# A change to a kernel

A Trainium2 kernel in Tile. Each change is traced through the code before it is run; then its result is given, and at the end why.

## The inputs

From the reference program:

~~~python
D_MODEL = 1024
BATCH = 1
SEQ = 512
DEPTH = 2
ROPE_THETA = 500000.0
EPS = 1e-6
NEG = -1e30
Q_BLOCK = 128
GROUP_WIDTH = D_MODEL // 4
D_MIX = 4 * GROUP_WIDTH
MLA_HEADS = 4
MLA_NOPE = 64
MLA_ROPE = 32
MLA_QK = MLA_NOPE + MLA_ROPE
MLA_V = GROUP_WIDTH // MLA_HEADS
MLA_Q_RANK = 256
MLA_KV_RANK = 128
CONV_WIDTH = 3
SG_CHUNK = 128
SG_GROUPS = 4
SG_GDIM = GROUP_WIDTH // SG_GROUPS
MOBA_HEADS = 4
MOBA_HD = GROUP_WIDTH // MOBA_HEADS
MOBA_ROT = MOBA_HD // 4
MOBA_BLOCK = 256
MOBA_TOPK = 3
SPLIT_SIZES = (
    MLA_Q_RANK, MLA_KV_RANK, MLA_ROPE, GROUP_WIDTH,
    GROUP_WIDTH, GROUP_WIDTH, GROUP_WIDTH, GROUP_WIDTH,
    GROUP_WIDTH, GROUP_WIDTH, GROUP_WIDTH,
    GROUP_WIDTH, GROUP_WIDTH, GROUP_WIDTH, GROUP_WIDTH,
)
D_IN = 3488
kernel_name = "hybrid_parallel_mla_conv_sgmlp_moba"
_drawn_inputs = setup_inputs
def setup_inputs(seed: int = 0) -> dict:
    key = jax.random.key(seed)
    ks = jax.random.split(key, 24)
    L, D, GW = DEPTH, D_MODEL, GROUP_WIDTH
    f32 = jnp.float32
    def nrm(k, shape, scale):
        return jax.random.normal(k, shape, f32) * scale
    def gain(k, shape):
        return 1.0 + 0.05 * jax.random.normal(k, shape, f32)
    x = jax.random.normal(ks[0], (BATCH, SEQ, D), f32)
    offset = jax.random.randint(ks[1], (BATCH, 1), 0, 4096, dtype=jnp.int32)
    positions = (offset + jnp.arange(SEQ, dtype=jnp.int32)[None, :]).astype(jnp.int32)
    return {
        "x": x,
        "positions": positions,
        "norm_g": gain(ks[2], (L, D)),
        "w_in": nrm(ks[3], (L, D, D_IN), D ** -0.5),
        "mla_q_norm_g": gain(ks[4], (L, MLA_Q_RANK)),
        "mla_w_uq": nrm(ks[5], (L, MLA_Q_RANK, MLA_HEADS * MLA_QK), MLA_Q_RANK ** -0.5),
        "mla_kv_norm_g": gain(ks[6], (L, MLA_KV_RANK)),
        "mla_w_ukv": nrm(ks[7], (L, MLA_KV_RANK, MLA_HEADS * (MLA_NOPE + MLA_V)), MLA_KV_RANK ** -0.5),
        "mla_q_g": gain(ks[8], (L, MLA_QK)),
        "mla_k_nope_g": gain(ks[9], (L, MLA_NOPE)),
        "mla_k_rope_g": gain(ks[10], (L, MLA_ROPE)),
        "conv_w": nrm(ks[11], (L, CONV_WIDTH, GW), CONV_WIDTH ** -0.5),
        "sg_ln_g": gain(ks[12], (L, GW)),
        "sg_ln_b": nrm(ks[13], (L, GW), 0.02),
        "sg_w": nrm(ks[14], (L, SG_GROUPS, SG_CHUNK, SG_CHUNK), SG_CHUNK ** -0.5),
        "sg_b": 1.0 + nrm(ks[15], (L, SG_GROUPS, SG_CHUNK), 0.1),
        "moba_q_g": gain(ks[16], (L, MOBA_HD)),
        "moba_k_g": gain(ks[17], (L, MOBA_HD)),
        "w_out": nrm(ks[18], (L, D_MIX, D), D_MIX ** -0.5),
    }
def setup_inputs(seed=0):
    import zlib
    import numpy as np
    out = dict(_drawn_inputs(seed))
    spreads = {}
    factors = {'mla_q_norm_g': 8.0,
     'mla_kv_norm_g': 8.0,
     'mla_q_g': 8.0,
     'mla_k_nope_g': 8.0,
     'mla_k_rope_g': 8.0,
     'sg_ln_g': 4.139,
     'sg_ln_b': 8.0,
     'moba_q_g': 8.0,
     'moba_k_g': 8.0}
    for name, (base, spread) in spreads.items():
        noise = np.random.default_rng([zlib.crc32(name.encode()), seed]).standard_normal(out[name].shape)
        drawn = base * np.exp(spread * noise) if base else spread * noise
        out[name] = __import__('jax').numpy.asarray(drawn.astype(out[name].dtype))
    for name, factor in factors.items():
        out[name] = (out[name] * factor).astype(out[name].dtype)
    return out
~~~

## The kernel

This version passes the check below. Parts that the changes do not touch are left out, as marked.

~~~python
from contextlib import ExitStack
import heapq
import math
import concourse.bass as bass
import concourse.tile as tile
from concourse import mybir
from concourse.masks import make_identity
from concourse._compat import with_exitstack
F32 = mybir.dt.float32
F32R = mybir.dt.float32r
I32 = mybir.dt.int32
AF = mybir.ActivationFunctionType
ALU = mybir.AluOpType
AX = mybir.AxisListType
P = 128
S = 512
NT = S // P
D = 1024
KT = D // P
DEPTH = 2
D_IN = 3488
GW = 256
EPS = 1e-6
BIG = 1e30
THETA = 500000.0
TWO_PI = 6.283185307179586
NRAW, NW, NT2 = 2, 6, 9
WSLACK = 0.0
AHEAD = 4
NWARM, NWARM2 = 3, 1
ROPET, MIXT = 7000.0, 23000.0
ROPEB, ROPEV = 400.0, 200.0
EARLY = ('sq0', 'sq1', 'sq2')
YORDER, YCUT = (2, 3, 0, 1, 4, 6, 5, 7), 6
WORDER = (1, 0, 2, 3)
TAIL = ((0, 256), (256, 512))
C_CQ, C_KV, C_GA, C_CH, C_CB, C_CC, C_GB = 0, 256, 416, 672, 928, 1184, 1440
C_SU, C_SV, C_GC, C_MQ, C_MK, C_MV, C_GD = 1696, 1952, 2208, 2464, 2720, 2976, 3232
def dram(ap, offset, pattern):
    return bass.AP(tensor=ap.tensor, offset=ap.offset + offset, ap=pattern)
def split_const(v, bits):
    e = math.floor(math.log2(abs(v))) + 1
    q = 2.0 ** (e - bits)
    a = round(v / q) * q
    return a, v - a
class Event:
    def __init__(self):
        self.t, self.waiters = None, []
class Order:
    def __init__(self):
        self.now = 0.0
        self.clk = {"A": 0.0, "V": 0.0, "G": 0.0, "D": 0.0}
        self.heap, self.seq = [], 0
        self.slots = {}
    def spawn(self, gen, due=None, prio=0):
        heapq.heappush(self.heap, (self.now if due is None else due, prio, self.seq, gen))
        self.seq += 1
    def set(self, ev, t):
        ev.t = t
        for prio, gen in ev.waiters:
            self.spawn(gen, self.now, prio)
        ev.waiters = []
    def resume(self, prio, gen):
        try:
            w = next(gen)
        except StopIteration:
            return
        if isinstance(w, Event):
            if w.t is None:
                w.waiters.append((prio, gen))
            else:
                self.spawn(gen, self.now, prio)
        else:
            self.spawn(gen, w, prio)
    def run(self):
        while self.heap:
            due = [x for x in self.heap if x[0] <= self.now]
            if not due:
                self.now = self.heap[0][0]
                continue
            x = min(due, key=lambda y: (y[1], y[0], y[2]))
            self.heap.remove(x)
            heapq.heapify(self.heap)
            self.resume(x[1], x[3])
class Slots:
    def __init__(self, order, n, make):
        self.o, self.make, self.free = order, make, [0.0] * n
        self.ev = []
    def get(self, ch, *a):
        if self.free:
            self.free.sort()
            t = self.free.pop(0)
        else:
            e = Event()
            self.ev.append(e)
            yield e
            t = e.slot
        ch.t = max(ch.t, t)
        return self.make(*a)
    def put(self, ch):
        if self.ev:
            e = self.ev.pop(0)
            e.slot = ch.t
            self.o.set(e, self.o.now)
        else:
            self.free.append(ch.t)
LAT, PELAT, SLACK, PEMARGIN = 130.0, 220.0, 300.0, 80.0
def free_size(ap):
    n = 1
    for d in ap.shape[1:]:
        n *= d
    return n
class Chain:
    def __init__(self, o, t=None):
        self.o = o
        self.t = o.now if t is None else t
        self.pe_t = None
    def _emit(self, e, cost, f, a, k):
        while self.t > self.o.now + SLACK:
            yield self.t - SLACK
        self.o.clk[e] = max(self.o.clk[e], self.t, self.o.now) + cost
        self.t = self.o.clk[e] + LAT
        f(*a, **k)
    def act(self, f, *a, **k):
        extra = sum(1 for x in ("accum_out", "scale", "bias") if x in k and not isinstance(k[x], float))
        return self._emit("A", 93 + 0.834 * free_size(a[1]) + 93 * extra, f, a, k)
    def dve(self, f, *a, **k):
        src = k["in0"] if "in0" in k else a[1]
        ptr = 61 if "scalar" in k and not isinstance(k["scalar"], float) else 0
        return self._emit("V", 68 + ptr + 1.047 * free_size(src), f, a, k)
    def dve_fast(self, f, *a, **k):
        return self._emit("V", 130 + 0.525 * free_size(a[0]), f, a, k)
    def pool(self, f, *a, **k):
        return self._emit("G", 160 + 2.1 * free_size(a[0]), f, a, k)
    def pow(self, f, *a, **k):
        return self._emit("G", 300 + 165 * free_size(a[0]), f, a, k)
    def pe(self, cost, f, *a, **k):
        if self.t != self.pe_t:
            while self.t + PEMARGIN > self.o.now:
                yield self.t + PEMARGIN
        self.o.now += cost
        self.t = self.pe_t = self.o.now + PELAT
        f(*a, **k)
    def wait(self, ev):
        while ev.t is None:
            yield ev
        self.t = max(self.t, ev.t)
def cost(n):
    return max(n / 2.4, 107.0) + 2.0
@with_exitstack
def hybrid_trunk(ctx: ExitStack, tc: tile.TileContext, x, positions, norm_g, w_c, w_f, w_t, w_o, mla_q_norm_g,
# ... lines 152 to 154 left out
    V, A, G, PE = nc.vector, nc.scalar, nc.gpsimd, nc.tensor
    cst = ctx.enter_context(tc.tile_pool(name="cst", bufs=1))
    lay = ctx.enter_context(tc.tile_pool(name="lay", bufs=1))
    big = ctx.enter_context(tc.tile_pool(name="big", bufs=1))
    rawp = ctx.enter_context(tc.tile_pool(name="rawp", bufs=NRAW))
    wsp = ctx.enter_context(tc.tile_pool(name="wsp", bufs=NW))
    t2p = ctx.enter_context(tc.tile_pool(name="t2p", bufs=NT2))
    wk = ctx.enter_context(tc.tile_pool(name="wk", bufs=1))
    v4p = ctx.enter_context(tc.tile_pool(name="v4p", bufs=4))
    tkp = ctx.enter_context(tc.tile_pool(name="tkp", bufs=2))
    pp = ctx.enter_context(tc.tile_pool(name="pp", bufs=1))
    sm = ctx.enter_context(tc.tile_pool(name="sm", bufs=6))
    ps = ctx.enter_context(tc.tile_pool(name="ps", bufs=1, space=bass.MemoryType.PSUM))
    dr = ctx.enter_context(tc.tile_pool(name="dr", bufs=1, space=bass.MemoryType.DRAM))
    ctx.enter_context(tc.manual_schedule())
    o = Order()
    def psum_slots(tag, n):
        return Slots(o, n, lambda name: ps.tile([P, S], F32, tag=tag, bufs=n, name=name))
    accS, trS, sS = psum_slots("acc", 3), psum_slots("tr", 2), psum_slots("s", 3)
    t2S = Slots(o, NT2, lambda name, dt=F32: t2p.tile([P, S], dt, tag="t2", name=name))
    v4S = Slots(o, 4, lambda name, shape, dt: v4p.tile(shape, dt, tag="v4", name=name))
    ydS = Slots(o, 2, lambda name, shape, dt: big.tile(shape, dt, tag="yd", bufs=2, name=name))
    tkS = Slots(o, 2, lambda name, d: tkp.tile([P, NT, 4, d], F32, tag="tk", name=name))
    hS = Slots(o, 2, lambda name: wk.tile([P, D], F32, tag="h", bufs=2, name=name))
    yaS = Slots(o, 1, lambda name: wk.tile([P, S], F32, tag="ya", name=name))
    obS = Slots(o, 1, lambda name: wk.tile([P, S], F32, tag="ob", name=name))
    zzS = Slots(o, 1, lambda name: wk.tile([P, S + 2], F32, tag="zz", name=name))
    vnS = Slots(o, 1, lambda name: wk.tile([P, GW], F32, tag="vn", name=name))
    rbS = Slots(o, 1, lambda name: wk.tile([P, 2, 64], F32, tag="rb", name=name))
    def p_slots(tag, n, dt):
        return Slots(o, 1, lambda name: pp.tile([P, n], dt, tag=tag, name=name))
# ... lines 186 to 188 left out
    rawS = Slots(o, NRAW, lambda name: rawp.tile([P, 1024], F32, tag="raw", name=f"raw_{name}"))
    wS = Slots(o, NW, lambda name: (wsp.tile([P, 1024], F32R, tag="whi", name=f"whi_{name}"),
                                    wsp.tile([P, 1024], F32R, tag="wlo", name=f"wlo_{name}")))
    def split2(ch, hi, lo, src):
        yield from ch.act(A.activation, hi, src, AF.Copy)
        yield from ch.dve(V.tensor_tensor, lo, src, hi.bitcast(F32), op=ALU.subtract)
    def mm3(ch, n, dst, sh, sl, mh, ml, first, last):
        c = cost(n)
        yield from ch.pe(c, PE.matmul, dst, sh, mh, start=first, stop=False)
        yield from ch.pe(c, PE.matmul, dst, sh, ml, start=False, stop=False)
        yield from ch.pe(c, PE.matmul, dst, sl, mh, start=False, stop=last)
    def dma(ch, nbytes, dst, src):
        o.clk["D"] = max(o.clk["D"], ch.t) + nbytes / 360.0
        nc.sync.dma_start(dst, src)
        ch.t = o.clk["D"] + 2000.0
    x1d = dr.tile([S, D], F32, name="x1d")
    class Unit:
        def __init__(self, src, a, b, name):
            self.src, self.a, self.b, self.name = src, a, b, name
            self.loaded, self.ready, self.wanted = Event(), Event(), False
            self.slots = eS if name[:-2] in EARLY else wS
        def view(self):
            n = self.a * self.b
            return (self.hi[:, :n].rearrange("p (a b) -> p a b", a=self.a),
                    self.lo[:, :n].rearrange("p (a b) -> p a b", a=self.a))
    units, order = {}, []
    early = []
    def early_make(name):
        i = early.pop(0)
        return tuple(y[:, 2 * i:2 * i + 2, :].rearrange("p k n -> p (k n)") for y in (yTh, yTl))
    eS = Slots(o, 0, early_make)
    def early_put(ch):
        early[:] = [0, 1, 2]
        for _ in range(3):
            eS.put(ch)
    def add_unit(*a):
        u = Unit(*a)
        units[u.name] = u
        u.idx = len(order)
        order.append(u)
    FEATS = ["ga0", "ga1", "ch0", "ch1", "cb0", "cb1", "cc0", "cc1", "gb0", "gb1", "su0", "su1",
             "gc0", "gc1", "gd0", "gd1"]
    TOKS = {"sq": ("sv", "mq"), "kv": ("mk", "mv")}
    SEQ = ["sq", "ga0", "ga1", "kv", "su0", "gc0", "ch0", "cc0", "gd0", "gd1",
# ... lines 233 to 283 left out
    def unit(ch, name):
        u = units[name]
        for v in order[u.idx:u.idx + AHEAD]:
            v.wanted = True
        yield from ch.wait(u.ready)
        return u.view()
    LOAD_HOOKS = {}
    def shared(slots, n):
        left = [n]
        def put(ch):
            left[0] -= 1
            if left[0] == 0:
                slots.put(ch)
        return put
    nhalf = cst.tile([P, 16], F32, name="nhalf")
    G.memset(nhalf, -0.5)
    ident = cst.tile([P, P], F32, name="ident")
    make_identity(nc, ident)
    maskb = cst.tile([P, S], F32, name="maskb")
    cosT = cst.tile([P, NT, 16], F32, name="cosT")
    sinT = cst.tile([P, NT, 16], F32, name="sinT")
    hTh = big.tile([P, KT, S], F32R, name="hTh")
    hTl = big.tile([P, KT, S], F32R, name="hTl")
    yTh = big.tile([P, KT - 2, S], F32R, name="yTh")
    yTl = big.tile([P, KT - 2, S], F32R, name="yTl")
    G.memset(maskb, 0.0)
    G.affine_select(out=maskb[:, 384:512], in_=maskb[:, 384:512], pattern=[[-1, P]], base=0,
                    channel_multiplier=1, compare_op=ALU.is_ge, fill=BIG)
    junk = cst.tile([P, GW], F32, name="junk")
    posi = cst.tile([P, NT], I32, name="posi")
    posf = cst.tile([P, NT], F32, name="posf")
    inv = cst.tile([P, 16], F32, name="inv")
# ... lines 316 to 320 left out
        ch = Chain(o)
        sc = yield from t2S.get(ch, "rope_scratch")
        def carve(i):
            return sc[:, i * 64:(i + 1) * 64].rearrange("p (t i) -> p t i", t=NT)
# ... lines 325 to 327 left out
        def free_engine():
            while True:
                if ch.t > o.now + SLACK:
                    yield ch.t - SLACK
                if o.clk["V"] <= o.now + ROPEV:
                    return True
                if o.clk["G"] <= o.now + SLACK:
                    return False
                yield o.now + 60.0
        def dv(f, *a, **k):
            if (yield from free_engine()):
                yield from ch.dve(getattr(V, f), *a, **k)
            else:
                yield from ch.pool(getattr(G, f), *a, **k)
        def stt(out, in0, c, in1, op0, op1):
            if (yield from free_engine()):
                yield from ch.dve(V.scalar_tensor_tensor, out, in0=in0, scalar=c, in1=in1, op0=op0, op1=op1)
            else:
                yield from ch.pool(G.tensor_scalar, tmp, in0, c, None, op0=op0)
                yield from dv("tensor_tensor", out, tmp, in1, op=op1)
# ... lines 348 to 378 left out
    def bcast(src, offset, n, name):
        tl = lay.tile([P, n], F32, tag=name, name=name)
        nc.sync.dma_start(tl, dram(src, offset, [[0, P], [1, n]]))
        return tl
    class Layer:
        pass
    def load_norm_gain(L):
        ch = Chain(o)
        L.ng = []
        for c in (0, 512):
            g = yield from t2S.get(ch, f"ng{c}_{L.l}")
            dma(ch, P * 2048, g, dram(norm_g, L.l * D + c, [[0, P], [1, 512]]))
            L.ng.append(g)
        o.set(L.ng_ev, ch.t)
    def load_params(L):
        l = L.l
        L.cg = lay.tile([P, 384], F32, tag="cg_b", name="cg_b")
        nc.sync.dma_start(L.cg[:, 0:256], dram(mla_q_norm_g, l * 256, [[0, P], [1, 256]]))
        nc.sync.dma_start(L.cg[:, 256:384], dram(mla_kv_norm_g, l * 128, [[0, P], [1, 128]]))
        L.gq = bcast(mla_q_g, l * 96, 96, "gq_b")
        L.gk = bcast(mla_k_nope_g, l * 64, 64, "gk_b")
        L.gr = bcast(mla_k_rope_g, l * 32, 32, "gr_b")
        L.lg = bcast(sg_ln_g, l * GW, GW, "lg_b")
        L.lb = bcast(sg_ln_b, l * GW, GW, "lb_b")
        L.dq = bcast(moba_q_g, l * 64, 64, "dq_b")
        L.dk = bcast(moba_k_g, l * 64, 64, "dk_b")
        L.sgb = lay.tile([P, 4], F32, tag="sgb", name="sgb")
        nc.sync.dma_start(L.sgb, dram(sg_b, l * 512, [[1, P], [P, 4]]))
        L.cw = lay.tile([P, 2, 3], F32, tag="cw", name="cw")
        for j in range(3):
            nc.sync.dma_start(L.cw[:, :, j], dram(conv_w, (l * 3 + j) * GW, [[1, P], [P, 2]]))
        L.par_t = o.now + 4000.0
        L.ssq = lay.tile([P, NT, 3], F32, tag="ssq", name="ssq")
        L.krt = lay.tile([P, NT, 32], F32, tag="krt", name="krt")
        def scale():
            ch = Chain(o, L.par_t)
            yield from ch.pool(G.tensor_scalar, L.gq, L.gq, -(96 ** -0.5), None, op0=ALU.mult)
            yield from ch.pool(G.tensor_scalar, L.dq, L.dq, -0.125, None, op0=ALU.mult)
        o.spawn(scale(), None if L.l else MIXT, 2)
    layers = []
    for l in range(DEPTH):
        L = Layer()
        L.l = l
        L.ng_ev = Event()
        L.hT = [[Event(), Event()] for _ in range(NT)]
        L.xss = [cst.tile([P, 4], F32, name=f"xss{t}_{l}") for t in range(NT)]
        L.qd = [Event() for _ in range(NT)]
        L.kd = [Event() for _ in range(NT)]
        L.stat = [Event() for _ in range(NT)]
        L.Vt, L.Mt, L.gates, L.gate_ev, L.MD = {}, {}, {}, {}, {}
        L.md_ev = {n: [Event() for _ in range(NT)] for n in ("mq", "mk", "mv")}
        L.vt_ev = [Event() for _ in range(NT)]
        L.y = [Event() for _ in range(KT)]
        L.xr = [Event() for _ in range(NT)]
        L.vn_ev = [Event() for _ in range(NT)]
        L.u, L.u_ev, L.b, L.b_ev = {}, {}, {}, {}
        L.mix_ev, L.mla_ev, L.QK_ev = Event(), Event(), Event()
        L.x = [None] * NT
        for n in ("ga0", "ga1", "gd0", "gd1"):
            L.gate_ev[n] = Event()
        for j in range(2):
            L.u_ev[j] = Event()
            L.b_ev[j] = [Event() for _ in range(3)]
        layers.append(L)
    def pow_rstd(ch, dst, src, n):
        return ch.pow(G.tensor_tensor, dst, src, nhalf[:, :n], op=ALU.pow)
    def square_half(ch, L, t, c, junk, xx):
        yield from ch.act(A.activation, junk, xx[:, c * 512:(c + 1) * 512], AF.Square, scale=D ** -0.5,
                          accum_out=L.xss[t][:, c:c + 1])
    def pre_norm(L, t, xx, t0, release):
        ch = Chain(o, t0)
        s1 = L.xss[t]
        yield from ch.pool(G.tensor_scalar, s1[:, 2:3], s1[:, 0:1], s1[:, 1:2], EPS, op0=ALU.add, op1=ALU.add)
        yield from pow_rstd(ch, s1[:, 3:4], s1[:, 2:3], 1)
        yield from ch.wait(L.ng_ev)
        h = yield from hS.get(ch, f"h{t}_{L.l}")
# ... lines 455 to 462 left out
        if t == NT - 1:
            for _ in range(2):
                (t2S if L.l else sS).put(ch)
        def half(c):
            c2 = Chain(o, tps[c])
            tp = yield from trS.get(c2, f"hT{t}_{c}_{L.l}")
            for k in range(4):
                kt = c * 4 + k
                yield from c2.pe(109.0, PE.transpose, tp[:, k * P:(k + 1) * P], h[:, kt * P:(kt + 1) * P], ident)
            hput(c2)
            yield from split2(c2, hTh[:, c * 4:c * 4 + 4, t * P:(t + 1) * P],
                              hTl[:, c * 4:c * 4 + 4, t * P:(t + 1) * P], tp.rearrange("p (k n) -> p k n", k=4))
            trS.put(c2)
            o.set(L.hT[t][c], c2.t)
        for c in range(2):
            o.spawn(half(c))
    def rope(ch, x1, x2, cb, sb, nh, nd, name):
        tab = yield from rbS.get(ch, f"rb{name}")
        n = nh * nd
        ta = tab[:, 0, :n].rearrange("p (h d) -> p h d", h=nh)
        tb = tab[:, 1, :n].rearrange("p (h d) -> p h d", h=nh)
        on_dve = o.clk["V"] + ROPEB < max(o.clk["G"], ch.t)
        for out_, in0, in1, op in ((ta, x2, sb, ALU.mult), (tb, x1, sb, ALU.mult), (x1, x1, cb, ALU.mult),
                                   (x2, x2, cb, ALU.mult), (x1, x1, ta, ALU.subtract), (x2, x2, tb, ALU.add)):
            if on_dve:
                yield from ch.dve(V.tensor_tensor, out_, in0, in1, op=op)
            else:
                yield from ch.pool(G.tensor_tensor, out_, in0, in1, op=op)
        rbS.put(ch)
    def low_stats(L, t, a, t0, done):
        ch = Chain(o, t0)
        ssq, krt = L.ssq, L.krt
        ct = L.ct[t]
        for i, (c0, c1) in enumerate(((384, 416), (256, 384), (0, 256))):
            yield from ch.act(A.activation, junk[:, :c1 - c0], a[:, c0:c1], AF.Square,
                              accum_out=ssq[:, t, 2 - i:3 - i])
        yield from ch.act(A.activation, krt[:, t, :], a[:, 384:416], AF.Copy)
        done(ch)
        m = sm.tile([P, 8], F32, tag="ms", name=f"ms{t}_{L.l}")
        yield from ch.dve(V.tensor_scalar, m[:, 0:1], ssq[:, t, 1:2], 1.0 / 128, EPS, op0=ALU.mult, op1=ALU.add)
        yield from ch.dve(V.tensor_scalar, m[:, 1:2], ssq[:, t, 2:3], 1.0 / 32, EPS, op0=ALU.mult, op1=ALU.add)
        yield from ch.dve(V.tensor_scalar, m[:, 2:3], ssq[:, t, 0:1], EPS / 256, EPS * EPS, op0=ALU.mult,
                          op1=ALU.add)
        yield from ch.dve(V.tensor_scalar, m[:, 3:4], ssq[:, t, 1:2], EPS / 128, EPS * EPS, op0=ALU.mult,
                          op1=ALU.add)
        yield from pow_rstd(ch, m[:, 4:6], m[:, 0:2], 2)
        L.ms[t] = m
        o.set(L.stat[t], ch.t)
        yield from ch.dve(V.scalar_tensor_tensor, krt[:, t, :], in0=krt[:, t, :], scalar=m[:, 5:6], in1=L.gr,
                          op0=ALU.mult, op1=ALU.mult)
        L.kr_left -= 1
# ... lines 514 to 516 left out
        yield from rope(ch, krt[:, :, 0:16], krt[:, :, 16:32], cosT, sinT, 4, 16, f"k{L.l}")
        yield from ch.wait(L.QK_ev)
        yield from ch.pool(G.tensor_copy, L.K[:, :, :, 64:96], krt.unsqueeze(2).to_broadcast([P, NT, 4, 32]))
        o.set(L.kr_ev, ch.t)
    def low_chain(L, t, a, t0):
        ch = Chain(o, max(t0, L.par_t))
        l = L.l
        done = shared(accS, 2)
        ct = yield from t2S.get(ch, f"ct{t}_{l}")
        L.ct[t] = ct
        o.spawn(low_stats(L, t, a, t0, done))
# ... lines 528 to 530 left out
        for k in range(3):
            yield from ch.pe(109.0, PE.transpose, tp[:, k * P:(k + 1) * P], ct[:, k * P:(k + 1) * P], ident)
        t2S.put(ch)
        c_h = yield from t2S.get(ch, f"cTh{t}_{l}", F32R)
        c_l = yield from t2S.get(ch, f"cTl{t}_{l}", F32R)
        yield from split2(ch, c_h[:, :384], c_l[:, :384], tp[:, :384])
        trS.put(ch)
# ... lines 538 to 545 left out
        yield from mm3(ch, 512, kv_ps, c_h[:, 256:384], c_l[:, 256:384], uk_h[:, 0, :], uk_l[:, 0, :], True, True)
        t2S.put(ch)
        t2S.put(ch)
        L.up_left -= 1
        if L.up_left == 0:
# ... lines 551 to 553 left out
    def q_chain(L, t, q_ps, t0):
        ch = Chain(o, t0)
        l = L.l
        if t == 0:
            L.Q = yield from tkS.get(ch, f"Q{l}", 96)
            L.K = yield from tkS.get(ch, f"K{l}", 96)
            o.set(L.QK_ev, ch.t)
        yield from ch.wait(L.QK_ev)
        Q = L.Q
        m = sm.tile([P, 8], F32, tag="m", name=f"mq{t}_{l}")
        qv = q_ps[:, :384].rearrange("p (h d) -> p h d", h=4)
        yield from ch.act(A.activation, Q[:, t], qv, AF.Copy)
        sS.put(ch)
        for h in range(4):
            yield from ch.act(A.activation, junk[:, :96], Q[:, t, h, :], AF.Square, accum_out=m[:, h:h + 1])
        yield from ch.wait(L.stat[t])
        ms = L.ms[t]
        yield from ch.dve(V.tensor_scalar, m[:, 0:4], m[:, 0:4], 1.0 / 96, ms[:, 2:3], op0=ALU.mult, op1=ALU.add)
        yield from pow_rstd(ch, m[:, 4:8], m[:, 0:4], 4)
        for h in range(4):
            yield from ch.dve(V.scalar_tensor_tensor, Q[:, t, h, :], in0=Q[:, t, h, :], scalar=m[:, 4 + h:5 + h],
                              in1=L.gq, op0=ALU.mult, op1=ALU.mult)
        yield from ch.wait(rope_ev)
        cb = cosT[:, t, :].unsqueeze(1).to_broadcast([P, 4, 16])
        sb = sinT[:, t, :].unsqueeze(1).to_broadcast([P, 4, 16])
        yield from rope(ch, Q[:, t, :, 64:80], Q[:, t, :, 80:96], cb, sb, 4, 16, f"q{t}{l}")
        o.set(L.qd[t], ch.t)
    def kv_chain(L, t, kv_ps, t0):
        ch = Chain(o, t0)
        l = L.l
        yield from ch.wait(L.QK_ev)
        K = L.K
        if t % 2 == 0:
            L.Vt[t // 2] = yield from v4S.get(ch, f"Vt{t}_{l}", [P, 2, 4, P], F32R)
            o.set(L.vt_ev[t // 2], ch.t)
        kv4 = kv_ps.rearrange("p (h d) -> p h d", h=4)
        m = sm.tile([P, 8], F32, tag="mk", name=f"mk{t}_{l}")
        yield from ch.act(A.activation, K[:, t, :, 0:64], kv4[:, :, 0:64], AF.Copy)
        tk = ch.t
        yield from ch.wait(L.stat[t])
        yield from ch.wait(L.vt_ev[t // 2])
        ms = L.ms[t]
        vt = L.Vt[t // 2][:, t % 2]
        v_in = kv4[:, :, 64:128]
        yield from ch.act(A.activation, vt[:, :, 0:64], v_in, AF.Copy, scale=ms[:, 4:5])
        yield from ch.dve(V.scalar_tensor_tensor, vt[:, :, 64:128], in0=v_in, scalar=ms[:, 4:5],
                          in1=vt[:, :, 0:64].bitcast(F32), op0=ALU.mult, op1=ALU.subtract)
        sS.put(ch)
        tv = ch.t
        ch = Chain(o, max(tk, L.stat[t].t))
        for h in range(4):
            yield from ch.act(A.activation, junk[:, :64], K[:, t, h, 0:64], AF.Square, accum_out=m[:, h:h + 1])
        yield from ch.dve(V.tensor_scalar, m[:, 0:4], m[:, 0:4], 1.0 / 64, ms[:, 3:4], op0=ALU.mult, op1=ALU.add)
        yield from pow_rstd(ch, m[:, 4:8], m[:, 0:4], 4)
        for h in range(4):
            yield from ch.dve(V.scalar_tensor_tensor, K[:, t, h, 0:64], in0=K[:, t, h, 0:64],
                              scalar=m[:, 4 + h:5 + h], in1=L.gk, op0=ALU.mult, op1=ALU.mult)
        o.set(L.kd[t], max(ch.t, tv))
    def sv_chain(L, t, a, t0, put):
        ch = Chain(o, t0)
        l = L.l
        if t == 0:
            L.vn = [(yield from v4S.get(ch, f"vnh{l}", [P, NT, GW], F32R)),
                    (yield from v4S.get(ch, f"vnl{l}", [P, NT, GW], F32R))]
            o.set(L.vn_alloc, ch.t)
        yield from ch.wait(L.vn_alloc)
        st = sm.tile([P, 6], F32, tag="bst", name=f"bst{t}_{l}")
        mv = sm.tile([P, 3], F32, tag="bmv", name=f"bmv{t}_{l}")
        yield from ch._emit("V", 340, V.bn_stats, (), dict(out=st, in_=a[:, 0:256]))
        yield from ch._emit("V", 80, V.bn_aggr, (), dict(out=mv[:, 0:2], in_=st))
        yield from ch.pool(G.tensor_scalar, mv[:, 1:2], mv[:, 1:2], 1.0, EPS, op0=ALU.mult, op1=ALU.add)
        yield from pow_rstd(ch, mv[:, 2:3], mv[:, 1:2], 1)
        v = yield from vnS.get(ch, f"vn{t}_{l}")
        yield from ch.dve(V.scalar_tensor_tensor, v, in0=a[:, 0:256], scalar=mv[:, 0:1], in1=L.lg,
                          op0=ALU.subtract, op1=ALU.mult)
        put(ch)
        yield from ch.dve(V.scalar_tensor_tensor, v, in0=v, scalar=mv[:, 2:3], in1=L.lb,
                          op0=ALU.mult, op1=ALU.add)
        yield from split2(ch, L.vn[0][:, t, :], L.vn[1][:, t, :], v)
        vnS.put(ch)
        o.set(L.vn_ev[t], ch.t)
    def mix_chain(L):
        ch = Chain(o)
# ... lines 637 to 640 left out
        yield from ch._emit("G", 600, G.affine_select, (),
                            dict(out=sgw, in_=sgw, pattern=[[0, 4], [1, P]], base=0, channel_multiplier=-1,
                                 compare_op=ALU.is_ge, fill=0.0))
        wsh = yield from t2S.get(ch, f"wsh{l}", F32R)
        wsl = yield from t2S.get(ch, f"wsl{l}", F32R)
        yield from split2(ch, wsh, wsl, sgw.rearrange("p g s -> p (g s)"))
        obS.put(ch)
        for t in range(NT):
            yield from ch.wait(L.vn_ev[t])
        L.mix = (yield from hS.get(ch, f"mix{l}")).rearrange("p (n g d) -> p n g d", n=NT, g=4)
# ... lines 651 to 666 left out
    def gate(ch, a, name):
        th = yield from t2S.get(ch, f"th_{name}")
        yield from ch.act(A.activation, th, a, AF.Tanh, scale=0.5)
        yield from ch.dve(V.scalar_tensor_tensor, th, in0=th, scalar=1.0, in1=a, op0=ALU.add, op1=ALU.mult)
        accS.put(ch)
        return th
    def y_tiles(L, kt):
        hi, lo = (yTh, yTl) if kt < 6 else L.yD
        return hi[:, kt % 6, :], lo[:, kt % 6, :]
    def put_y(ch, L, kt, yv):
        if kt == 6:
            L.yD = []
            for i in range(2):
                L.yD.append((yield from ydS.get(ch, f"yD{i}_{L.l}", [P, 2, S], F32R)))
        yield from split2(ch, *y_tiles(L, kt), yv)
        o.set(L.y[kt], ch.t)
    def su_chain(j):
        def f(L, a, t0):
# ... lines 685 to 687 left out
            accS.put(ch)
            yield from ch.wait(L.mix_ev)
            mt = yield from trS.get(ch, f"mixT{j}_{L.l}")
            for t in range(NT):
# ... lines 692 to 700 left out
    def finish(ch, L, kt, yv, tg):
        yield from ch.dve(V.scalar_tensor_tensor, yv, in0=yv, scalar=0.5, in1=tg, op0=ALU.mult, op1=ALU.mult)
        t2S.put(ch)
        yield from put_y(ch, L, kt, yv)
    def gc_chain(j):
        def f(L, a, t0):
            ch = Chain(o, t0)
            tg = yield from gate(ch, a, f"gc{j}_{L.l}")
            yield from ch.wait(L.u_ev[j])
            yield from finish(ch, L, 4 + j, L.u[j], tg)
            t2S.put(ch)
        return f
    def ch_chain(j):
        def f(L, a, t0):
            ch = Chain(o, t0)
            L.b[j] = yield from t2S.get(ch, f"chs{j}_{L.l}")
            yield from ch.act(A.activation, L.b[j], a, AF.Copy)
            accS.put(ch)
            o.set(L.b_ev[j][0], ch.t)
        return f
    def cc_chain(j):
        def f(L, a, t0):
# ... lines 723 to 730 left out
            for i in (1, 2):
                yield from ch.dve(V.scalar_tensor_tensor, c, in0=zz[:, i:S + i], scalar=L.cw[:, j, i:i + 1],
                                  in1=c, op0=ALU.mult, op1=ALU.add)
            zzS.put(ch)
            o.set(L.b_ev[j][1], ch.t)
        return f
    def cb_chain(j):
        def f(L, a, t0):
            ch = Chain(o, t0)
            yield from ch.wait(L.b_ev[j][1])
            yield from ch.dve(V.tensor_tensor, L.b[j], a, L.b[j], op=ALU.mult)
            accS.put(ch)
            o.set(L.b_ev[j][2], ch.t)
        return f
    def gb_chain(j):
        def f(L, a, t0):
            ch = Chain(o, t0)
            tg = yield from gate(ch, a, f"gb{j}_{L.l}")
            yield from ch.wait(L.b_ev[j][2])
            yield from finish(ch, L, 2 + j, L.b[j], tg)
            t2S.put(ch)
        return f
    def g_chain(name):
        def f(L, a, t0):
            ch = Chain(o, t0)
            L.gates[name] = yield from gate(ch, a, f"{name}_{L.l}")
            o.set(L.gate_ev[name], ch.t)
        return f
    def mqk_chain(nm):
        def f(L, t, a, t0, put):
            ch = Chain(o, t0)
            l = L.l
            gn = L.dq if nm == "mq" else L.dk
            if t == 0:
                L.MD[nm] = yield from ydS.get(ch, f"{nm}{l}", [P, NT, 4, 64], F32)
                o.set(L.md_alloc[nm], ch.t)
            yield from ch.wait(L.md_alloc[nm])
            dst = L.MD[nm]
            a4 = a[:, 0:256].rearrange("p (h d) -> p h d", h=4)
            m = sm.tile([P, 8], F32, tag="m" if nm == "mq" else "mk", name=f"m{nm}{t}_{l}")
            yield from ch.act(A.activation, dst[:, t], a4, AF.Copy)
            put(ch)
            for h in range(4):
                yield from ch.act(A.activation, junk[:, :64], dst[:, t, h, :], AF.Square, accum_out=m[:, h:h + 1])
            yield from ch.pool(G.tensor_scalar, m[:, 0:4], m[:, 0:4], 1.0 / 64, EPS, op0=ALU.mult, op1=ALU.add)
            yield from pow_rstd(ch, m[:, 4:8], m[:, 0:4], 4)
            for h in range(4):
                yield from ch.dve(V.scalar_tensor_tensor, dst[:, t, h, :], in0=dst[:, t, h, :],
                                  scalar=m[:, 4 + h:5 + h], in1=gn, op0=ALU.mult, op1=ALU.mult)
            yield from ch.wait(rope_ev)
            ce = cosT[:, t, :].rearrange("p (i two) -> p i two", two=2)[:, :, 0]
            se = sinT[:, t, :].rearrange("p (i two) -> p i two", two=2)[:, :, 0]
            yield from rope(ch, dst[:, t, :, 0:8], dst[:, t, :, 8:16], ce.unsqueeze(1).to_broadcast([P, 4, 8]),
                            se.unsqueeze(1).to_broadcast([P, 4, 8]), 4, 8, f"{nm}{t}{l}")
            o.set(L.md_ev[nm][t], ch.t)
        return f
    def mv_chain(L, t, a, t0, put):
        ch = Chain(o, t0)
        if t % 2 == 0:
            L.Mt[t // 2] = yield from v4S.get(ch, f"Mt{t}_{L.l}", [P, 2, 4, P], F32R)
            o.set(L.mt_ev[t // 2], ch.t)
        yield from ch.wait(L.mt_ev[t // 2])
        mt = L.Mt[t // 2][:, t % 2]
        yield from split2(ch, mt[:, :, 0:64], mt[:, :, 64:128], a[:, 0:256].rearrange("p (h d) -> p h d", h=4))
        put(ch)
        o.set(L.md_ev["mv"][t], ch.t)
    class Head:
        pass
    def soft_chain(H, qt, s, t0):
        ch = Chain(o, t0)
        n = (qt + 1) * P
        pr = yield from pS[qt].get(ch, f"p{H.name}{qt}")
        mn = sm.tile([P, 4], F32, tag="mn", name=f"mn{H.name}{qt}")
        yield from ch.dve(V.tensor_tensor_reduce, out=pr, in0=s[:, :n], in1=maskb[:, S - n:S], scale=1.0,
                          scalar=BIG, op0=ALU.add, op1=ALU.min, accum_out=mn[:, 0:1])
        sS.put(ch)
        yield from ch.act(A.activation, pr, pr, AF.Exp, scale=-1.0, bias=mn[:, 0:1], accum_out=mn[:, 1:2])
        yield from ch.dve(V.reciprocal, mn[:, 2:3], mn[:, 1:2])
        if o.clk["A"] + 0.4 * n < o.clk["V"]:
            yield from ch.act(A.activation, pr, pr, AF.Copy, scale=mn[:, 2:3])
        else:
            yield from ch.dve_fast(V.tensor_scalar, pr, pr, mn[:, 2:3], None, op0=ALU.mult)
        H.pr[qt] = pr
        o.set(H.soft[qt], ch.t)
    def pt_all(H):
        for kb in range(NT):
            ch = Chain(o)
            yield from pt_block(ch, H, kb)
# ... lines 819 to 831 left out
    def pt_split(ch, H, kb, tp, n):
        ph = yield from phS[kb].get(ch, f"ph{H.name}{kb}")
        pl = yield from plS[kb].get(ch, f"pl{H.name}{kb}")
        yield from split2(ch, ph, pl, tp[:, :n])
        trS.put(ch)
        H.pt[kb] = (ph, pl)
        o.set(H.pt_ev[kb], ch.t)
    def pv_chain(L, H):
        ch = Chain(o)
# ... lines 841 to 873 left out
    def tsplit(ch, parts, tp):
        for hi, lo, src in parts(tp):
            yield from split2(ch, hi, lo, src)
    def heads(L, grp, Vt, prep, qk):
        prev = None
        ya_box, ya_left, ya_ev = None, None, None
        for h in range(4):
            H = Head()
# ... lines 882 to 899 left out
    def mla_heads(L):
# ... lines 901 to 905 left out
        def prep(H):
            H.prep_ev = [Event(), Event()]
            H.op = [None, None]
            def part(i, src):
                ch = Chain(o)
                tp = yield from trS.get(ch, f"t{i}{H.name}")
# ... lines 912 to 921 left out
            def free(ch):
                for _ in range(4):
                    t2S.put(ch)
# ... lines 925 to 929 left out
        def qk(ch, H, qt, s):
            (qh, ql), (kh, kl) = H.op
            n = (qt + 1) * P
            yield from mm3(ch, n, s, qh[:96, qt * P:n], ql[:96, qt * P:n], kh[:96, :n], kl[:96, :n], True, True)
        yield from heads(L, "a", L.Vt, prep, qk)
        o.set(L.mla_ev, o.now)
    def moba_heads(L):
        ch0 = Chain(o)
        for t in range(NT):
            for nm in ("mq", "mk", "mv"):
                yield from ch0.wait(L.md_ev[nm][t])
        yield from ch0.wait(L.mla_ev)
        pair = {}
        def prep(H):
# ... lines 944 to 976 left out
            def free(ch):
                for _ in range(3):
                    t2S.put(ch)
# ... lines 980 to 982 left out
        def qk(ch, H, qt, s):
            n = (qt + 1) * P
            qs, kd, kl = (pair[k, H.h % 2] for k in ("mq", "mk", "kl"))
            yield from ch.pe(cost(n), PE.matmul, s, qs[:, qt * P:n], kd[:, :n], start=True, stop=False)
            yield from ch.pe(cost(n), PE.matmul, s, qs[:, qt * P:n], kl[:, :n], start=False, stop=True)
        yield from heads(L, "d", L.Mt, prep, qk)
    def load_x(L, src, t, name):
        ch = Chain(o)
        L.x[t] = yield from v4S.get(ch, name, [P, D], F32)
        dma(ch, P * D * 4, L.x[t], src[t * P:(t + 1) * P, :])
        o.set(L.xr[t], ch.t)
    def load_residual(L):
        for t in range(NT):
            yield from load_x(L, x[0] if L.l == 0 else x1d, t, f"xr{t}_{L.l}")
    def out_chain(L, half, t, a, t0, c0=0, c1=512):
        ch = Chain(o, t0)
        l = L.l
# ... lines 1000 to 1010 left out
            def release(c):
                c2 = Chain(o, max(c.t, tend))
                v4S.put(c2)
            o.spawn(pre_norm(layers[l + 1], t, L.x[t], ch.t, release))
    def main():
        m = Chain(o)
        def tok(L, n, width, t, dst, us):
            for k in range(KT):
                if n == "c" and k % 4 == 0:
                    yield from m.wait(L.hT[t][k // 4])
                if t == 0 and k % 2 == 0:
                    us.append((yield from unit(m, f"{n}{k // 2}_{L.l}")))
                wh, wlo = us[k // 2]
                yield from mm3(m, width, dst, hTh[:, k, t * P:(t + 1) * P], hTl[:, k, t * P:(t + 1) * P],
                               wh[:, k % 2, :], wlo[:, k % 2, :], k == 0, k == KT - 1)
                if t == NT - 1 and k % 2 == 1:
                    done_unit(f"{n}{k // 2}_{L.l}")
                yield o.now
        def done_unit(name):
            if units[name].slots is not eS:
                units[name].slots.put(m)
        early_put(m)
        for L in layers:
# ... lines 1034 to 1072 left out
            for half in range(2):
                us = {}
                def part(t, a, i0, i1, c0=0, c1=512):
                    for i in range(i0, i1):
                        k = YORDER[i]
# ... lines 1078 to 1120 left out
        for _ in range(NWARM):
# ... lines 1122 to 1132 left out
        def after(t):
            def f():
                o.spawn(load_x(L0, x[0], t, f"x{t}_0"))
            return f
# ... lines 1137 to 1147 left out
            def pre(t):
                ch = Chain(o)
                h = None
                for c in range(2):
                    yield from ch.wait(L0.x0[c] if t == 0 else L0.xr[t])
                    if c == 0:
                        h = yield from sS.get(ch, f"sq{t}")
                    yield from square_half(ch, L0, t, c, h, L0.x[t])
                sS.put(ch)
                yield from pre_norm(L0, t, L0.x[t], ch.t, v4S.put)
# ... lines 1158 to 1161 left out
        for _ in range(NWARM2):
# ... lines 1163 to 1186 left out
_INS = ['x', 'positions', 'norm_g', 'w_c', 'w_f', 'w_t', 'w_o', 'mla_q_norm_g', 'mla_w_uq', 'mla_kv_norm_g',
        'mla_w_ukv', 'mla_q_g', 'mla_k_nope_g', 'mla_k_rope_g', 'conv_w', 'sg_ln_g', 'sg_ln_b', 'sg_w', 'sg_b',
        'moba_q_g', 'moba_k_g']
_OUTS = [((1, 512, 1024), 'float32')]
def kernel(**inputs):
# ... lines 1192 to 1199 left out
    for name in _INS:
        a = _np.ascontiguousarray(inputs[name])
        arrays[f"in_{name}_dram"] = a
        args.append(nc.dram_tensor(f"in_{name}_dram", a.shape, _mybir.dt.from_np(a.dtype), kind="ExternalInput").ap())
    for i, (shape, dtype) in enumerate(_OUTS):
        dt = _mybir.dt.from_np(_np.dtype(dtype))
        args.append(nc.dram_tensor(f"out_{i}_dram", shape, dt, kind="ExternalOutput").ap())
# ... lines 1207 to 1212 left out
~~~

## The check

Each version is built for the chip and then run in the instruction-level simulator with its race detector on. The run must end, and the outputs must be finite and agree with the reference within bounds. A version can fail by a data race, a semaphore race, a deadlock, NaN or inf, wrong values, a read of memory that it has not written, or a refusal by the build. The simulator fills memory that was never written with NaN and refuses most reads of bytes that still belong to an earlier tile. Tile gives a tile its slot at its first write; tiles of one tag take their slots in the order in which the code first writes them, while other ready work may be reordered; a deadlock over slots is found when the kernel is built. The race detector takes semaphore waits and drains, with what follows from them, as order. Queue order serves between TensorE's matmuls and transposes, except in the row-tile case below; on another engine it does not order a compute instruction's write after an earlier compute instruction's read, whatever the distance. It also counts as data races, when nothing orders them, two engines on one PSUM bank and 32-partition quadrant, reads included; two matmuls from different row tiles of one tiling mode into one bank and quadrant; and two Pool instructions in which different Q7 cores both read or both write the same 16 partitions, the cores being counted from each operand's start partition. A wait on an engine's compute instruction covers its earlier compute instructions. Most reads of SBUF or PSUM bytes last written under another tensor's name are refused, padding included.

## Change 1, to the kernel above

~~~diff
--- before.py
+++ after.py
@@ -413,7 +413,10 @@
         def scale():
             ch = Chain(o, L.par_t)
             yield from ch.pool(G.tensor_scalar, L.gq, L.gq, -(96 ** -0.5), None, op0=ALU.mult)
+            yield from ch.pool(G.tensor_tensor, L.gq[:, 0:64], L.gq[:, 0:64], L.gk, op=ALU.mult)
             yield from ch.pool(G.tensor_scalar, L.dq, L.dq, -0.125, None, op0=ALU.mult)
+            yield from ch.pool(G.tensor_tensor, L.dq[:, 16:64], L.dq[:, 16:64], L.dk[:, 16:64], op=ALU.mult)
+            o.set(L.gain_ev, ch.t)
         o.spawn(scale(), None if L.l else MIXT, 2)
     layers = []
     for l in range(DEPTH):
@@ -432,7 +435,7 @@
         L.xr = [Event() for _ in range(NT)]
         L.vn_ev = [Event() for _ in range(NT)]
         L.u, L.u_ev, L.b, L.b_ev = {}, {}, {}, {}
-        L.mix_ev, L.mla_ev, L.QK_ev = Event(), Event(), Event()
+        L.mix_ev, L.mla_ev, L.QK_ev, L.gain_ev = Event(), Event(), Event(), Event()
         L.x = [None] * NT
         for n in ("ga0", "ga1", "gd0", "gd1"):
             L.gate_ev[n] = Event()
@@ -476,6 +479,23 @@
             o.set(L.hT[t][c], c2.t)
         for c in range(2):
             o.spawn(half(c))
+    def head_squares(ch, dst, src, d, name):
+        sq = yield from t2S.get(ch, f"sq{name}")
+        sq = sq[:, :4 * d].rearrange("p (h d) -> p h d", h=4)
+        yield from ch.act(A.activation, sq, src, AF.Square)
+        c2 = Chain(o, ch.t)
+        yield from c2.dve(V.tensor_reduce, dst, sq, AX.X, ALU.add)
+        t2S.put(c2)
+        return c2.t
+    def times(ch, dst, x, y):
+        if o.clk["V"] + ROPEB < max(o.clk["G"], ch.t):
+            yield from ch.dve(V.tensor_tensor, dst, x, y, op=ALU.mult)
+        else:
+            yield from ch.pool(G.tensor_tensor, dst, x, y, op=ALU.mult)
+    def heads_of(row, h=4):
+        return row.unsqueeze(1).to_broadcast([P, h, row.shape[-1]])
+    def per_head(r, d):
+        return r.unsqueeze(2).to_broadcast([P, 4, d])
     def rope(ch, x1, x2, cb, sb, nh, nd, name):
         tab = yield from rbS.get(ch, f"rb{name}")
         n = nh * nd
@@ -494,17 +514,13 @@
         ssq, krt = L.ssq, L.krt
         ct = L.ct[t]
         for i, (c0, c1) in enumerate(((384, 416), (256, 384), (0, 256))):
-            yield from ch.act(A.activation, junk[:, :c1 - c0], a[:, c0:c1], AF.Square,
+            yield from ch.act(A.activation, junk[:, :c1 - c0], a[:, c0:c1], AF.Square, scale=(c1 - c0) ** -0.5,
                               accum_out=ssq[:, t, 2 - i:3 - i])
         yield from ch.act(A.activation, krt[:, t, :], a[:, 384:416], AF.Copy)
         done(ch)
         m = sm.tile([P, 8], F32, tag="ms", name=f"ms{t}_{L.l}")
-        yield from ch.dve(V.tensor_scalar, m[:, 0:1], ssq[:, t, 1:2], 1.0 / 128, EPS, op0=ALU.mult, op1=ALU.add)
-        yield from ch.dve(V.tensor_scalar, m[:, 1:2], ssq[:, t, 2:3], 1.0 / 32, EPS, op0=ALU.mult, op1=ALU.add)
-        yield from ch.dve(V.tensor_scalar, m[:, 2:3], ssq[:, t, 0:1], EPS / 256, EPS * EPS, op0=ALU.mult,
-                          op1=ALU.add)
-        yield from ch.dve(V.tensor_scalar, m[:, 3:4], ssq[:, t, 1:2], EPS / 128, EPS * EPS, op0=ALU.mult,
-                          op1=ALU.add)
+        yield from ch.dve(V.tensor_scalar, m[:, 0:2], ssq[:, t, 1:3], EPS, None, op0=ALU.add)
+        yield from ch.dve(V.tensor_scalar, m[:, 2:4], ssq[:, t, 0:2], EPS, EPS * EPS, op0=ALU.mult, op1=ALU.add)
         yield from pow_rstd(ch, m[:, 4:6], m[:, 0:2], 2)
         L.ms[t] = m
         o.set(L.stat[t], ch.t)
@@ -563,20 +579,23 @@
         m = sm.tile([P, 8], F32, tag="m", name=f"mq{t}_{l}")
         qv = q_ps[:, :384].rearrange("p (h d) -> p h d", h=4)
         yield from ch.act(A.activation, Q[:, t], qv, AF.Copy)
+        tc = ch.t
+        ts = yield from head_squares(ch, m[:, 0:4], qv, 96, f"q{t}{l}")
         sS.put(ch)
-        for h in range(4):
-            yield from ch.act(A.activation, junk[:, :96], Q[:, t, h, :], AF.Square, accum_out=m[:, h:h + 1])
-        yield from ch.wait(L.stat[t])
+        c2 = Chain(o, ts)
+        yield from c2.wait(L.stat[t])
         ms = L.ms[t]
-        yield from ch.dve(V.tensor_scalar, m[:, 0:4], m[:, 0:4], 1.0 / 96, ms[:, 2:3], op0=ALU.mult, op1=ALU.add)
-        yield from pow_rstd(ch, m[:, 4:8], m[:, 0:4], 4)
-        for h in range(4):
-            yield from ch.dve(V.scalar_tensor_tensor, Q[:, t, h, :], in0=Q[:, t, h, :], scalar=m[:, 4 + h:5 + h],
-                              in1=L.gq, op0=ALU.mult, op1=ALU.mult)
+        yield from c2.dve(V.tensor_scalar, m[:, 0:4], m[:, 0:4], 1.0 / 96, ms[:, 2:3], op0=ALU.mult, op1=ALU.add)
+        yield from pow_rstd(c2, m[:, 4:8], m[:, 0:4], 4)
+        ch = Chain(o, tc)
+        yield from ch.wait(L.gain_ev)
+        yield from times(ch, Q[:, t], Q[:, t], heads_of(L.gq))
         yield from ch.wait(rope_ev)
         cb = cosT[:, t, :].unsqueeze(1).to_broadcast([P, 4, 16])
         sb = sinT[:, t, :].unsqueeze(1).to_broadcast([P, 4, 16])
         yield from rope(ch, Q[:, t, :, 64:80], Q[:, t, :, 80:96], cb, sb, 4, 16, f"q{t}{l}")
+        ch.t = max(ch.t, c2.t)
+        yield from ch.dve(V.tensor_tensor, Q[:, t], Q[:, t], per_head(m[:, 4:8], 96), op=ALU.mult)
         o.set(L.qd[t], ch.t)
     def kv_chain(L, t, kv_ps, t0):
         ch = Chain(o, t0)
@@ -589,7 +608,7 @@
         kv4 = kv_ps.rearrange("p (h d) -> p h d", h=4)
         m = sm.tile([P, 8], F32, tag="mk", name=f"mk{t}_{l}")
         yield from ch.act(A.activation, K[:, t, :, 0:64], kv4[:, :, 0:64], AF.Copy)
-        tk = ch.t
+        tk = yield from head_squares(ch, m[:, 0:4], kv4[:, :, 0:64], 64, f"k{t}{l}")
         yield from ch.wait(L.stat[t])
         yield from ch.wait(L.vt_ev[t // 2])
         ms = L.ms[t]
@@ -601,13 +620,9 @@
         sS.put(ch)
         tv = ch.t
         ch = Chain(o, max(tk, L.stat[t].t))
-        for h in range(4):
-            yield from ch.act(A.activation, junk[:, :64], K[:, t, h, 0:64], AF.Square, accum_out=m[:, h:h + 1])
         yield from ch.dve(V.tensor_scalar, m[:, 0:4], m[:, 0:4], 1.0 / 64, ms[:, 3:4], op0=ALU.mult, op1=ALU.add)
         yield from pow_rstd(ch, m[:, 4:8], m[:, 0:4], 4)
-        for h in range(4):
-            yield from ch.dve(V.scalar_tensor_tensor, K[:, t, h, 0:64], in0=K[:, t, h, 0:64],
-                              scalar=m[:, 4 + h:5 + h], in1=L.gk, op0=ALU.mult, op1=ALU.mult)
+        yield from ch.dve(V.tensor_tensor, K[:, t, :, 0:64], K[:, t, :, 0:64], per_head(m[:, 4:8], 64), op=ALU.mult)
         o.set(L.kd[t], max(ch.t, tv))
     def sv_chain(L, t, a, t0, put):
         ch = Chain(o, t0)
@@ -769,19 +784,23 @@
             a4 = a[:, 0:256].rearrange("p (h d) -> p h d", h=4)
             m = sm.tile([P, 8], F32, tag="m" if nm == "mq" else "mk", name=f"m{nm}{t}_{l}")
             yield from ch.act(A.activation, dst[:, t], a4, AF.Copy)
+            tc = ch.t
+            ts = yield from head_squares(ch, m[:, 0:4], a4, 64, f"{nm}{t}{l}")
             put(ch)
-            for h in range(4):
-                yield from ch.act(A.activation, junk[:, :64], dst[:, t, h, :], AF.Square, accum_out=m[:, h:h + 1])
-            yield from ch.pool(G.tensor_scalar, m[:, 0:4], m[:, 0:4], 1.0 / 64, EPS, op0=ALU.mult, op1=ALU.add)
-            yield from pow_rstd(ch, m[:, 4:8], m[:, 0:4], 4)
-            for h in range(4):
-                yield from ch.dve(V.scalar_tensor_tensor, dst[:, t, h, :], in0=dst[:, t, h, :],
-                                  scalar=m[:, 4 + h:5 + h], in1=gn, op0=ALU.mult, op1=ALU.mult)
+            c2 = Chain(o, ts)
+            yield from c2.pool(G.tensor_scalar, m[:, 0:4], m[:, 0:4], 1.0 / 64, EPS, op0=ALU.mult, op1=ALU.add)
+            yield from pow_rstd(c2, m[:, 4:8], m[:, 0:4], 4)
+            ch = Chain(o, tc)
+            yield from ch.wait(L.gain_ev)
+            d = 64 if nm == "mq" else 16
+            yield from times(ch, dst[:, t, :, 0:d], dst[:, t, :, 0:d], heads_of(gn[:, 0:d]))
             yield from ch.wait(rope_ev)
             ce = cosT[:, t, :].rearrange("p (i two) -> p i two", two=2)[:, :, 0]
             se = sinT[:, t, :].rearrange("p (i two) -> p i two", two=2)[:, :, 0]
             yield from rope(ch, dst[:, t, :, 0:8], dst[:, t, :, 8:16], ce.unsqueeze(1).to_broadcast([P, 4, 8]),
                             se.unsqueeze(1).to_broadcast([P, 4, 8]), 4, 8, f"{nm}{t}{l}")
+            ch.t = max(ch.t, c2.t)
+            yield from ch.dve(V.tensor_tensor, dst[:, t], dst[:, t], per_head(m[:, 4:8], 64), op=ALU.mult)
             o.set(L.md_ev[nm][t], ch.t)
         return f
     def mv_chain(L, t, a, t0, put):
~~~

### Trace

1. The diff, in order:
 - `scale()`: two Pool multiplies fold `L.gk` into `L.gq[:, 0:64]` and `L.dk[:, 16:64]` into `L.dq[:, 16:64]`, then set `L.gain_ev`.
 - Layer set-up: a new Event per layer.
 - Helpers: `head_squares` (a t2 tile), `times`, `heads_of`, `per_head`.
 - `low_stats`: Square gains a scale; four small tensor_scalars become two, on `ssq` and `m[:, 0:4]`.
 - `q_chain`: squares from PSUM, gain before rope, rstd after rope; tags t2, m.
 - `kv_chain`: squares from PSUM, rstd multiply without `gk`; tags t2, mk.
 - `mqk_chain`: the same pattern on `dst`, with gain width 64 or 16.

2. Is the MLA fold right? Before, the score was q·gq·k·gk over dims 0 to 63. Now `L.gq[:, 0:64]` carries `-(96 ** -0.5)`·gq·gk and K nope carries only rstd, so each product is unchanged. Dims 64:96 keep gq on Q, applied before rope as before. The key side of those dims is `krt` times `L.gr`, untouched. The per-head rstd is one scalar for all 96 dims, so it commutes with the rotation. This closes on `heads_of(L.gq)` followed by `per_head(m[:, 4:8], 96)`.

3. Is the MoBA fold right? Rotated dims are 0:16 (`dst[:, t, :, 0:8]`, `8:16`). A key gain there cannot move through the rotation, and it does not: `d = 64 if nm == "mq" else 16` keeps dk on 0:16 of the key. Dims 16:64 have dk inside dq. Block choice could depend on the key alone, but S=512 with blocks of 256 has two blocks and top-3, so all causal blocks are taken. The product is equal.

4. `low_stats` by indices. i=0 covers 384:416, scale 32^-0.5, into ssq 2; i=1 covers 128 columns into ssq 1; i=2 covers 256 columns into ssq 0. ACT computes func(scale·in), so the accumulations are means. `m[:, 0:2]` from `ssq[:, t, 1:3]` plus EPS gives kv then kr, as before. `m[:, 2:4]` from `ssq[:, t, 0:2]`·EPS + EPS² gives q then kv, as before. `pow_rstd` reads `m[:, 0:2]` and `m[:, 5:6]` is still the kr rstd. The left-out lines of `low_stats` are not judged.

5. Means in the heads. `head_squares` gives the raw sum over d; then 1/96 with `ms[:, 2:3]`, 1/64 with `ms[:, 3:4]`, and 1/64 with EPS for MoBA. The sums are over unscaled projections, since the squares come from `qv`, `kv4[:, :, 0:64]` and `a4`, the sources of the copies. The values match the old accumulators.

6. Operands. Square reads PSUM on ScalarE and writes SBUF; `sq[:, :4*d]` is at most 384 of 512 columns and is fully written before the reduce. The reduce is fp32 on VectorE along the free dim, [P,4,96] to [P,4]. It is passed positionally as (dst, sq, AX.X, ALU.add); no printed line shows that builder's argument order, which leaves a small risk. The Pool path of `times` has only SBUF operands (Q, dst, gains), so the PSUM ban for Pool is not touched. Step-0 broadcasts resemble `krt.unsqueeze(2).to_broadcast` on Pool and the rope tables on VectorE. All operands start at partition 0, so the different-quadrant hang in the Trainium skill's VectorE page does not arise.

7. Name checks. `tc = ch.t` in `q_chain` and `f` hides the TileContext only in those functions, and neither uses it otherwise; the slot lambdas close over their pools. Tile names `sqq00`, `sqk00`, `sqmq00`, `sqmk00` are distinct for each chain. `c2.dve` takes its cost from `a[1]`, which is `sq`.

8. Who writes the gains before the readers? `times` runs after `ch.wait(L.gain_ev)`, and the event is set after the fourth Pool op has been traced. Program order therefore has the fold before the reads, and Tile adds semaphores from the accesses. In `scale()` the gq multiply reads what the preceding Pool op wrote, on the same partitions, also tracked. `L.gk` and `L.dk` come from `bcast` DMAs traced earlier in `load_params`. The mk chain reads `L.dk[:, 0:16]`, which the fold does not write.

9. Can `gain_ev` never come? `scale()` waits only on time: `o.spawn(scale(), None if L.l else MIXT, 2)`. `run` jumps `now` when nothing is due, so it fires at 23000 or later in layer 0. `q_chain` has called `sS.put(ch)` and the mqk chain `put(ch)` before this wait, so no PSUM slot is held over it.

10. Do the `sm` tiles run out? Tag "m" has 6 buffers with no Slots guard, and takes 4 q tiles plus 4 mq tiles a layer. Lifetime now extends past `gain_ev` and `rope_ev` to the last multiply. The seventh first write is mq at t=2; it needs at least one of the six earlier tiles finished. One c tile costs 8·3·~175 ns ≈ 4.2 µs on PE and one sq tile 8·3·215 ≈ 5.2 µs. From the first c tile to mq t=2 is about 4·4.2 + 3·5.2 ≈ 32 µs of PE time, while `scale()` is due at 23 µs and adds about 1.2 µs of Pool cost. q0 should have its final multiply emitted by then. Tag "mk" is easier: kv tiles do not wait on gain or rope, and mk comes after ga1. The spacing closes it by estimate; the left-out part of `main` bars an exact count.

11. Does t2 lock up? Nine slots. `head_squares` holds an sS or acc PSUM slot while asking for a t2 slot, a new edge. `low_chain` holds `c_h`, `c_l` while it asks for sS. A cycle through sS needs every t2 slot held, by chains that wait for sS or by other holders. With sS held by q0, kv0 and q1, chain 0 has made its two puts; chains 1 to 3 hold at most 6. The other holders, such as ga0, ga1, rope scratch or wsh/wsl, would have to fill 3 more at that moment. At 4.2 µs between low chains, three rarely pile up; t2 is also returned straight after the reduce by `t2S.put(c2)`. For mk the pattern of `gate`, t2 asked for with an acc held, is the same kind of demand. Possible but not shown.

12. Races. ACT and VectorE both read `kv_ps`: Square, Copy with scale, then scalar_tensor_tensor. The language's bank tracking serialises two engines on one bank. In `q_chain` the rope writes 64:96 of Q, then VectorE rewrites all of Q after; these are tracked accesses. The release of `q_ps` follows its last reader, Square, in program order.

13. Layer change: the `lay` tags have one buffer, and the gain readers remain in the same chains; `gk` is now read earlier, in `scale()`, which only shortens its life.

14. Weighing: values, operands and ordering close. The riskiest access is the longer-lived `m` tile, read in `per_head(m[:, 4:8], ...)`, together with the t2 demand under a held PSUM slot; `t2S.put(c2)` and the PE spacing answer them. No fault is certain; a pass is forecast, with a slot deadlock as the leading alternative.

Verdict before the run: it passes the check (chance of passing: 77 in 100).

### Result

The version deadlocked.

~~~text
DeadlockException: Deadlock detected!
Tile mmq2_0_856 (needed by I-871, InstTensorReduce from kernel.py::123) is waiting for a slot of tag 'm' of pool 'sm' (bufs=6); all of that tag's slots are held by mmq0_0_732, mmq1_0_798, mq0_0_412, mq1_0_526, mq2_0_648, mq3_0_704.
Tile raw_kv3_0_931 (needed by I-932, InstDMACopy from kernel.py::202) is waiting for a slot of tag 'raw' of pool 'rawp' (bufs=2); all of that tag's slots are held by raw_kv1_0_782, raw_kv2_0_834.
If the tiles on a line above must be live at the same time, raise bufs= for their tag or give some of them another tag.
  line 1226, in kernel: with _tile.TileContext(nc) as tc:
~~~

## Trying a fix

I-871, the reduce in `head_squares`, is the first write of mmq2_0, the seventh tile of tag `m` (bufs=6). The holders are all four q tiles, mq0 to mq3, and mmq0 and mmq1. Each now lives until `per_head(m[:, 4:8], ...)`, emitted only after `gain_ev`, `rope_ev` and the rope. Likely those VectorE multiplies stand behind I-871, so none can release a slot; step 10's time estimate failed. The raw_kv3_0 line is likely a consequence. The change moved the last reader of `m` behind the waits. A layer makes 4 + 4 such tiles, so a repair must supply 8 slots. Tag `mk` has the same count and gets 8. Tags `ms` and `bmv` need only 4 a layer; cutting them from 6 keeps the SBUF total unchanged.

~~~diff
--- before.py
+++ after.py
@@ -519,5 +519,5 @@
         yield from ch.act(A.activation, krt[:, t, :], a[:, 384:416], AF.Copy)
         done(ch)
-        m = sm.tile([P, 8], F32, tag="ms", name=f"ms{t}_{L.l}")
+        m = sm.tile([P, 8], F32, tag="ms", bufs=4, name=f"ms{t}_{L.l}")
         yield from ch.dve(V.tensor_scalar, m[:, 0:2], ssq[:, t, 1:3], EPS, None, op0=ALU.add)
         yield from ch.dve(V.tensor_scalar, m[:, 2:4], ssq[:, t, 0:2], EPS, EPS * EPS, op0=ALU.mult, op1=ALU.add)
@@ -577,5 +577,5 @@
         yield from ch.wait(L.QK_ev)
         Q = L.Q
-        m = sm.tile([P, 8], F32, tag="m", name=f"mq{t}_{l}")
+        m = sm.tile([P, 8], F32, tag="m", bufs=8, name=f"mq{t}_{l}")
         qv = q_ps[:, :384].rearrange("p (h d) -> p h d", h=4)
         yield from ch.act(A.activation, Q[:, t], qv, AF.Copy)
@@ -607,5 +607,5 @@
             o.set(L.vt_ev[t // 2], ch.t)
         kv4 = kv_ps.rearrange("p (h d) -> p h d", h=4)
-        m = sm.tile([P, 8], F32, tag="mk", name=f"mk{t}_{l}")
+        m = sm.tile([P, 8], F32, tag="mk", bufs=8, name=f"mk{t}_{l}")
         yield from ch.act(A.activation, K[:, t, :, 0:64], kv4[:, :, 0:64], AF.Copy)
         tk = yield from head_squares(ch, m[:, 0:4], kv4[:, :, 0:64], 64, f"k{t}{l}")
@@ -634,5 +634,5 @@
         yield from ch.wait(L.vn_alloc)
         st = sm.tile([P, 6], F32, tag="bst", name=f"bst{t}_{l}")
-        mv = sm.tile([P, 3], F32, tag="bmv", name=f"bmv{t}_{l}")
+        mv = sm.tile([P, 3], F32, tag="bmv", bufs=4, name=f"bmv{t}_{l}")
         yield from ch._emit("V", 340, V.bn_stats, (), dict(out=st, in_=a[:, 0:256]))
         yield from ch._emit("V", 80, V.bn_aggr, (), dict(out=mv[:, 0:2], in_=st))
@@ -783,5 +783,5 @@
             dst = L.MD[nm]
             a4 = a[:, 0:256].rearrange("p (h d) -> p h d", h=4)
-            m = sm.tile([P, 8], F32, tag="m" if nm == "mq" else "mk", name=f"m{nm}{t}_{l}")
+            m = sm.tile([P, 8], F32, tag="m" if nm == "mq" else "mk", bufs=8, name=f"m{nm}{t}_{l}")
             yield from ch.act(A.activation, dst[:, t], a4, AF.Copy)
             tc = ch.t
~~~

With 8 slots every `m` and `mk` tile of one layer can be live together, and layer 1 starts on them only after layer 0's heads have consumed Q, K and the MoBA tiles. The same holds for `ms` and `bmv` with 4. Four slots are added and four removed, each padded to 32 bytes, so space should hold. What remains is a t2 slot deadlock or a value fault that this one hid; neither is indicated by the message. Chance of passing: 86 in 100.

The patched version passed the check.

The run confirms that eight slots for `m` clear the deadlock; on a chip the patched version was not run. The patch cures the fault for the check and keeps all of the change. It gives up slack in `ms` and `bmv`. The `mk` hunk, and the `ms` and `bmv` cuts made for space, are not proven alone. The forecast's claim about when layer 1 starts rests on left-out lines. The sentence that "a repair must supply 8 slots" is too strict: eight are enough in this run, but seven were not tried, and an earlier release of `m` could also serve.

## Why change 1 failed

The rule is that of the check: a deadlock over slots is found at the build. It arises where a tile first written needs a slot and each release that could free one stands behind that write, either in one engine's order or through a wait on another engine. No `Slots` object guards `sm`. Before the change the last read of `m` was the `scalar_tensor_tensor` gains, ahead of `yield from ch.wait(rope_ev)`, so six slots rotated among eight tiles a layer.

On a chip. The build stops while the instructions are being ordered, so no program exists and nothing reaches a chip.

The trace in hindsight. Step 10 went wrong. It found the place, the unguarded six buffers, the lengthened lifetime and even mq at t=2, then let "The spacing closes it by estimate" settle it. The estimate set 32 µs of PE time against the 23 µs due time of `scale()` and 1.2 µs of Pool work. It assumed "q0 should have its final multiply emitted by then".

It left out what the printed code puts between. `scale()` runs at priority 2. In the code's cost model `times` over 384 elements costs 160 + 2.1·384 ≈ 966 ns on Pool. Each `rope` emits six operations one after another behind one `rbS` slot, about 6·(160 + 2.1·64 + 130) ≈ 2.5 µs for MLA on Pool, and several chains may queue. These costs alone do not add up to the gap in the estimate, and the time of `rope_ev` and much of `main` are left out, so which delay decided is not shown. Nor did the step place the final multiply against the mq reduce in VectorE's order. Eight demands on six slots with no `get` or `put` had no line that closed them.

Step 14 then repeated that estimate as an answer. Step 11's t2 demand is unchanged in the patched version, which passes.

To carry over. When a change moves a small tile's last read behind new waits, count the tiles of its tag across all chains against `bufs`. Where the count is larger, check that some slot's release does not stand behind the first write that needs it, either in one engine's order or through a wait on another engine. A timing estimate does not guard a tag that no `Slots` object guards.
